# A change to a kernel

A Trainium2 kernel in raw Bass. Each change is traced through the code before it is run; then its result is given, and at the end why.

## The inputs

From the reference program:

~~~python
D_MODEL = 1024
BATCH = 1
SEQ = 1024
DEPTH = 2
HEAD_DIM = 64
N_RET_HEADS = 6
N_GM_HEADS = 4
N_FOX_HEADS = 6
D_RET = N_RET_HEADS * HEAD_DIM
D_GM = N_GM_HEADS * HEAD_DIM
D_FOX = N_FOX_HEADS * HEAD_DIM
D_MIX = D_RET + D_GM + D_FOX
CHUNK = 128
D_FF = 2816
CONV_W = 3
ROPE_BASE = 10000.0
EPS = 1e-6
NEG_INF = -1e30
SPLIT_SIZES = (D_RET, D_RET, D_RET, D_RET, D_GM, D_GM, D_FOX, D_FOX, D_FOX, N_FOX_HEADS)
D_IN = sum(SPLIT_SIZES)
kernel_name = "hybrid_retention_gmlp_fox_block"
_drawn_inputs = setup_inputs
def setup_inputs(seed: int = 0) -> dict:
    key = jax.random.key(seed)
    ks = jax.random.split(key, 20)
    L, D = DEPTH, D_MODEL
    def nrm(k, shape, s):
        return jax.random.normal(k, shape, jnp.float32) * s
    return {
        "x": nrm(ks[0], (BATCH, SEQ, D), 1.0),
        "c": nrm(ks[1], (BATCH, D), 1.0),
        "ada_w": nrm(ks[2], (L, D, 6 * D), 0.5 * D ** -0.5),
        "ada_b": nrm(ks[3], (L, 6 * D), 0.02),
        "norm1_g": 1.0 + nrm(ks[4], (L, D), 0.02),
        "w_in": nrm(ks[5], (L, D, D_IN), D ** -0.5),
        "ret_norm_g": 1.0 + nrm(ks[6], (L, N_RET_HEADS, HEAD_DIM), 0.02),
        "gm_ln_g": 1.0 + nrm(ks[7], (L, D_GM), 0.02),
        "gm_ln_b": nrm(ks[8], (L, D_GM), 0.02),
        "gm_ws": nrm(ks[9], (L, N_GM_HEADS, CHUNK, CHUNK), CHUNK ** -0.5),
        "gm_bs": 1.0 + nrm(ks[10], (L, N_GM_HEADS, CHUNK), 0.02),
        "fox_qn_g": 1.0 + nrm(ks[11], (L, HEAD_DIM), 0.02),
        "fox_kn_g": 1.0 + nrm(ks[12], (L, HEAD_DIM), 0.02),
        "fox_bf": jax.random.uniform(ks[13], (L, N_FOX_HEADS), jnp.float32, 2.0, 6.0),
        "w_o": nrm(ks[14], (L, D_MIX, D), D_MIX ** -0.5),
        "norm2_g": 1.0 + nrm(ks[15], (L, D), 0.02),
        "w_up": nrm(ks[16], (L, D, 2 * D_FF), D ** -0.5),
        "conv_w": nrm(ks[17], (L, CONV_W, 2 * D_FF), CONV_W ** -0.5),
        "conv_b": nrm(ks[18], (L, 2 * D_FF), 0.02),
        "w_down": nrm(ks[19], (L, D_FF, D), D_FF ** -0.5),
    }
def setup_inputs(seed=0):
    import zlib
    import numpy as np
    out = dict(_drawn_inputs(seed))
    spreads = {}
    factors = {'norm1_g': 6.683,
     'ret_norm_g': 8.0,
     'gm_ln_g': 8.0,
     'gm_ln_b': 8.0,
     'gm_bs': 8.0,
     'fox_qn_g': 8.0,
     'fox_kn_g': 8.0,
     'norm2_g': 6.637,
     'conv_b': 7.145}
    for name, (base, spread) in spreads.items():
        noise = np.random.default_rng([zlib.crc32(name.encode()), seed]).standard_normal(out[name].shape)
        drawn = base * np.exp(spread * noise) if base else spread * noise
        out[name] = __import__('jax').numpy.asarray(drawn.astype(out[name].dtype))
    for name, factor in factors.items():
        out[name] = (out[name] * factor).astype(out[name].dtype)
    return out
~~~

## The kernel

This version passes the check below. Parts that the changes do not touch are left out, as marked.

~~~python
from contextlib import ExitStack
import concourse.bass as bass
from concourse import mybir
import numpy as np
F32 = mybir.dt.float32
F32R = mybir.dt.float32r
BF16 = mybir.dt.bfloat16
ALU = mybir.AluOpType
ACT = mybir.ActivationFunctionType
AX = mybir.AxisListType
P = 128
D = 1024
S = 1024
L = 2
KT = D // P
TT = S // P
# ... lines 17 to 20 left out
DG = GH * DH
FF = 2816
FT = FF // P
GROUPS = (6, 5)
EPS = 1e-6
MROW, CROW = 96, 64
C3 = 3 * P
CV = DG + 6
# ... lines 29 to 31 left out
class Tally:
    ORDER = (("norm1", 1), ("gm", 1), ("pair", PAIRS - 1), ("last", 1), ("wo", 1), ("norm2", 1))
    ROUND = (("upF", 1), ("upA", GROUPS[0] - 1), ("dnA", KT // 2), ("upB", GROUPS[1]), ("dnB", KT // 2))
    def __init__(self, sem, unit=1, before=0, rounds=2, **per_trip):
        per_trip.setdefault("last", per_trip.get("pair", 0))
        per_trip.setdefault("upF", per_trip.get("upA", 0))
        self.rounds = rounds
        self.sem, self.n, self.unit, self.before = sem, per_trip, unit, before
        self.start, at = {}, 0
        for phase, trips in self.ORDER:
            self.start[phase] = at
            at += trips * per_trip.get(phase, 0)
        self.head, at = at, 0
        for phase, trips in self.ROUND:
            self.start[phase] = at
            at += trips * per_trip.get(phase, 0)
        self.round = at
        self.layer = self.head + rounds * self.round
    def at(self, pos, k=0):
        l, phase = pos[0], pos[1]
        base = self.start[phase] + k + self.before
        v = l * (self.layer * self.unit)
        if phase in ("upF", "upA", "dnA", "upB", "dnB"):
            base += self.head
            if self.rounds == 2:
                base += pos[2] * self.round
            trip = pos[3]
        else:
            trip = pos[2] if len(pos) > 2 else 0
        if self.n.get(phase, 0):
            v = v + trip * (self.n[phase] * self.unit)
        return v + (base * self.unit + (self.unit == 1))
def units():
    return [(h, g, j, max(0, j - 4 * g) * P) for h in range(2) for g in range(2) for j in range(4 * g + 4)]
def build(nc, t):
    ctx = ExitStack()
    with ctx:
        base = (nc.sbuf_base + 63) // 64 * 64
        top = [base]
        def at(name, shape, dt, offset):
            return nc.alloc_sbuf_tensor_at(name, shape, dt, offset=offset)
        def put(name, shape, dt=F32):
            size = int(np.prod(shape[1:])) * (2 if dt == BF16 else 4)
# ... lines 75 to 80 stand in the diff
        mixr = at("mixr", [P, KT, S], F32, hlo_at)
        WCOL = KT * C3
        whi_at, wlo_at = [], []
        whi, wlo, wraw = [], [], []
        for b in range(2):
            whi_at.append(top[0])
# ... lines 87 to 111 left out
        dots = put("dots", [P, 48])
        dot = put("dot", [P, 2])
        adab = put("adab", [P, L, 48])
        n1g = put("n1g", [P, L, KT])
        n2g = put("n2g", [P, L, KT])
        mcol = put("mcol", [P, 48])
# ... lines 118 to 136 left out
        e_at = top[0]
# ... lines 138 to 146 left out
        vg = at("vg", [P, TT, DG], F32, e_at)
        ug = at("ug", [P, TT, DG], F32, e_at + 8192)
# ... lines 149 to 165 left out
        rkT = at("rkT", [P, S], F32, e_at + 28672)
        sil = at("sil", [P, S], F32, e_at + 32768)
        qd = [at(f"qd{i}", [P, P], F32, e_at + 18432 + 512 * i) for i in range(2)]
        end = e_at + 36864
        fmix = at("fmix", [P, S], F32, end)
        sc = [at(f"sc{i}", [P, 2 * P], F32, o) for i, o in enumerate((e_at + 19456, end + 4096))]
# ... lines 172 to 181 stand in the diff
        mixd = nc.dram_tensor("mixd", [KT, P, S], F32, kind="Internal").ap()
        cumd = nc.dram_tensor("cumd", [6, S], F32, kind="Internal").ap()
        def sem(name):
            return ctx.enter_context(nc.semaphore(name))
        updn = dict(upF=0, upA=1, upB=1)
        dn = dict(upF=1, dnA=1, dnB=1)
        full = [Tally(sem(f"full{b}"), **n) for b, n in enumerate([
            dict(gm=5, pair=8, wo=4, **updn),
            dict(gm=5, pair=8),
            dict(gm=3, pair=22, wo=4, **updn),
            dict(gm=2, pair=11),
            dict(gm=3, pair=21, **dn),
# ... lines 194 to 196 left out
        free = [Tally(sem(f"free{b}"), **n) for b, n in enumerate([
# ... lines 198 to 202 left out
            dict(gm=2, pair=9),
# ... lines 204 to 213 stand in the diff
        sq_done = Tally(sem("sq_done"), before=8, rounds=1, wo=8, dnB=2)
        acc_step = Tally(sem("acc_step"), before=8, rounds=1, wo=8, dnB=2)
        rstd_done = Tally(sem("rstd_done"), norm1=1, norm2=1)
        h_full = Tally(sem("h_full"), norm1=8, norm2=8)
        h_hi = Tally(sem("h_hi"), norm1=8, norm2=8, wo=8)
# ... lines 219 to 228 stand in the diff
        fg_scaled = Tally(sem("fg_scaled"), gm=1)
        prep = Tally(sem("prep"), norm1=9)
        v_gelu = Tally(sem("v_gelu"), gm=8)
        ln_step = Tally(sem("ln_step"), gm=26)
        ln_rs = Tally(sem("ln_rs"), gm=2)
# ... lines 234 to 236 left out
        gate_s = Tally(sem("gate_s"), gm=3)
        cum_out = Tally(sem("cum_out"), 16, gm=1)
        fq_in = Tally(sem("fq_in"), pair=8)
        rq_in = Tally(sem("rq_in"), pair=8)
        f_sq = Tally(sem("f_sq"), pair=1)
        f_ss = Tally(sem("f_ss"), pair=1)
        f_rs = Tally(sem("f_rs"), pair=2)
# ... lines 244 to 270 left out
        def start_at_one(eng, *tallies):
            for tally in tallies:
                eng.sem_inc(tally.sem, 1)
        def own(eng):
            eng.sem_inc(passed[eng.engine], 1)
        def banks(lead):
            return ps[:, lead:lead + 2, :].rearrange("p b c -> p (b c)")
        def chunk(buf, cols, k):
            return buf[:, 0:k * cols].rearrange("p (k c) -> p k c", k=k)
        def mlp_phases(eng, l, j, up, down, between=None):
            for n, (phase_up, phase_dn) in enumerate((("upA", "dnA"), ("upB", "dnB"))):
# ... lines 282 to 287 left out
                if between is not None and n == 1 and j == 1:
                    between(l)
                with eng.Fori(0, KT // 2 - 1) as o:
# ... lines 291 to 301 stand in the diff
                sp.dma_start(dst.ap(), t[name]).then_inc(const_in, 16)
# ... lines 303 to 319 stand in the diff
                def pair(pos, p):
# ... lines 321 to 324 left out
                    sp.dma_start(chunk(wraw[0], C3, KT), t["w_mix"][l, 2 * p]).then_inc(w_raw[0].sem, 16)
                    sp.wait_ge(full[6].sem, full[6].at(pos))
                    own(sp)
                    sp.dma_start(chunk(wgraw, P, KT), t["w_gate"][l, p]).then_inc(wg_raw.sem, 16)
# ... lines 329 to 348 left out
                for k in MIX_EARLY:
# ... lines 350 to 375 stand in the diff
                            own(sp)
                            sp.wait_ge(full[4 + 2 * b].sem, full[4 + 2 * b].at(pos))
                            own(sp)
# ... lines 379 to 386 stand in the diff
            start_at_one(pool, prep, ws_mask)
            pool.memset(maskb.ap(), 0.0).then_inc(mask_zero, 1)
            pool.memset(maskT.ap(), 0.0).then_inc(mask_zero, 1)
            pool.dma_start(condb.ap(), t["c"].partition_broadcast(P)).then_inc(c_in.sem, 16)
# ... lines 391 to 396 left out
            with pool.Fori(0, L) as l:
                n1 = (l, "norm1")
# ... lines 399 to 446 left out
                    pool.wait_ge(cum_out.sem, cum_out.at((l, "pair", 0)))
# ... lines 448 to 470 left out
                pool.dma_start(condo.ap(), t["c"].partition_broadcast(P)).then_inc(c_in.sem, 16)
                pool.wait_ge(pv_done.sem, pv_done.at(wo))
# ... lines 473 to 479 stand in the diff
            pool.wait_ge(free[4].sem, free[4].at(end))
# ... lines 481 to 485 left out
        def _(pe):
# ... lines 487 to 490 left out
            def tokens(b, cols, pos, n0):
                hi, lo = chunk(whi[b], cols, KT), chunk(wlo[b], cols, KT)
# ... lines 493 to 511 left out
            def norm(pos, acc, sq):
                pe.wait_ge(free[6].sem, free[6].at(pos))
                pe.wait_ge(free[7].sem, free[7].at(pos))
                pe.wait_ge(acc_step.sem, acc_step.at(pos))
                for s in range(2):
                    pe.matmul(ps[:, 6 + s, :], ones.ap(), acc[:, s * HALF:(s + 1) * HALF], start=True, stop=False)
                pe.wait_ge(sq_done.sem, sq_done.at(pos))
                for s in range(2):
                    mm = pe.matmul(ps[:, 6 + s, :], ones.ap(), sq[1][:, s * HALF:(s + 1) * HALF], start=False, stop=True)
                mm.then_inc(full[6].sem, 1)
            start_at_one(pe, *full, pv_done, y_done, sc_second)
            pe.wait_ge(const_in, 16 * NCONST)
            pe.wait_ge(mask_set, 2)
# ... lines 525 to 535 stand in the diff
                        mm = three(ps[:, i, 0:CV], hhi[:, k, i * P:(i + 1) * P], hlo[:, k, i * P:(i + 1) * P],
                                   hi[:, k, :], lo[:, k, :], k == 0, k == KT - 1)
# ... lines 538 to 572 left out
                    pe.wait_ge(prep.sem, prep.at((l, "norm1"), 9))
# ... lines 574 to 680 left out
                for o in range(KT):
                    lead = 2 * (o % 2)
                    b, c, first, cols = ((0, o, 0, C3), (1, o - 3, 0, C3), (0, o - 6, 4, 2 * P))[o // 3]
                    pe.wait_ge(free[lead].sem, free[lead].at(wo, o // 2))
                    if o % 3 == 0:
                        pe.wait_ge(w_lo[b].sem, w_lo[b].at(wo, first + 4))
                    def ready(k):
                        pe.wait_ge(h_lo.sem, h_lo.at(wo, MIX_ORDER.index(k) + 1))
                    features(lead, chunk(whi[b], cols, KT)[:, :, c * P:(c + 1) * P],
                             chunk(wlo[b], cols, KT)[:, :, c * P:(c + 1) * P], hhi, hlo, MIX_ORDER, ready if o == 0 else None)
                norm((l, "norm2"), acc2, sq2)
# ... lines 692 to 698 stand in the diff
                            if lead == 0:
                                features(*w[b])
                        if lead:
                            for k in range(KT):
                                pe.wait_ge(h_lo.sem, h_lo.at((l, "norm2"), k + 1))
                                for b in range(2):
                                    features(*w[b], part=(k,), done=(k == KT - 1))
                    def down(pos, n, o, following):
                        for b in range(2):
                            pe.wait_ge(w_lo[b].sem, w_lo[b].at(pos, 1))
                            pe.wait_ge(free[4 + 2 * b].sem, free[4 + 2 * b].at(pos))
                            def ready(k):
                                pe.wait_ge(g_lo.sem, g_lo.at((l, ("upF", "upB")[n], j, 0), k + 1))
# ... lines 712 to 715 left out
        def _(act):
            def split_hi(b, pos, pieces, size, k=0, raw=0):
                act.wait_ge(w_raw[b].sem, w_raw[b].at(pos, raw + 1))
# ... lines 719 to 724 stand in the diff
                act.activation(rstd.ap(), banks(6), ACT.Ln, scale=1.0 / D, bias=epsc.ap()).then_inc(free[6].sem, 1)
                act.wait_ge(free[6].sem, free[6].at(pos, 1))
                act.activation(rstd.ap(), rstd.ap(), ACT.Exp, scale=-0.5).then_inc(rstd_done.sem, 1)
                for k in range(KT):
# ... lines 729 to 747 stand in the diff
                    act.wait_ge(full[i].sem, full[i].at(gm, 1))
                    act.activation(vg[:, i, :], ps[:, i, 0:DG], ACT.Gelu_apprx_tanh).then_inc(v_gelu.sem, 1)
                for i in range(TT):
                    act.wait_ge(full[i % 2].sem, full[i % 2].at(gm, i // 2 + 2))
                    act.activation(ug[:, i, :], ps[:, i % 2, 0:DG], ACT.Gelu_apprx_tanh).then_inc(free[i % 2].sem, 1)
                    if i == 3:
                        act.wait_ge(ln_step.sem, ln_step.at(gm, 16))
                        act.activation(lnrs.ap(), lnmv[:, :, 1], ACT.Ln, bias=epsc.ap()).then_inc(ln_rs.sem, 1)
# ... lines 756 to 771 left out
                    act.wait_ge(prep.sem, prep.at((l, "norm1"), 9))
# ... lines 773 to 789 left out
                    act.wait_ge(fg_scaled.sem, fg_scaled.at((l, "gm"), 1))
# ... lines 791 to 832 left out
                act.copy(hhi[:, MIX_ORDER[7], :], ry.ap()).then_inc(h_hi.sem, 1)
                act.wait_ge(c_in.sem, c_in.at(wo, 1))
                act.activation(condo.ap(), condo.ap(), ACT.Silu).then_inc(cond_done.sem, 1)
                for o in range(KT):
                    act.wait_ge(free[2 * (o % 2)].sem, free[2 * (o % 2)].at(wo, o // 2 + 1))
                    if o >= 2:
                        act.wait_ge(acc_step.sem, acc_step.at(wo, o))
# ... lines 840 to 846 stand in the diff
                for j in range(2):
# ... lines 848 to 857 stand in the diff
                                act.wait_ge(g_lo.sem, g_lo.at(pos))
                            act.activation(y.ap(), banks(lead + 2 * b), ACT.Identity, bias=cb[:, bass.ds(f, 1), b],
# ... lines 860 to 872 stand in the diff
                                split_block(b, following)
                        for b in range(2 * n * j):
                            act.wait_ge(free[4 + 2 * b].sem, free[4 + 2 * b].at(pos, 1))
                            act.wait_ge(acc_step.sem, acc_step.at(pos, b))
                            act.activation(sq1[b].ap(), x[:, bass.ds(2 * o + b, 1), :].rearrange("p a s -> p (a s)"),
                                           ACT.Square).then_inc(sq_done.sem, 1)
                    mlp_phases(act, l, j, up, down)
        @block.vector
        def _(dve):
            def split_lo(b, pos, pieces, size, k=0):
                n = size // pieces
                for i in range(pieces):
                    dve.wait_ge(w_hi[b].sem, w_hi[b].at(pos, k + i + 1))
# ... lines 886 to 891 stand in the diff
                for k in range(KT + 1):
                    if k < KT:
                        if k >= 2:
                            dve.wait_ge(h_lo.sem, h_lo.at(pos, k - 1))
                        dve.scalar_tensor_tensor(hf[k % 2].ap(), x[:, k, :], mcol[:, scale + k:scale + k + 1], rstd.ap(),
                                                 ALU.mult, ALU.mult).then_inc(h_full.sem, 1)
                    if k > 0:
                        m = k - 1
                        dve.wait_ge(h_hi.sem, h_hi.at(pos, m + 1))
                        dve.scalar_tensor_tensor(hlo[:, m, :], hf[m % 2].ap(), mcol[:, shift + m:shift + m + 1],
                                                 hhi[:, m, :].bitcast(F32), ALU.add, ALU.subtract).then_inc(h_lo.sem, 1)
            def add_squares(acc, slot, step_pos, k, sq_pos, n):
                dve.wait_ge(sq_done.sem, sq_done.at(sq_pos, n))
                dve.wait_ge(acc_step.sem, acc_step.at(step_pos, k - 1))
# ... lines 906 to 923 stand in the diff
                dve.wait_ge(sq_done.sem, k + 2)
                dve.wait_ge(acc_step.sem, k + 2)
                dve.tensor_tensor(acc1.ap(), acc1.ap(), sq1[k % 2].ap(), ALU.add).then_inc(acc_step.sem, 1)
            with dve.Fori(0, L) as l:
                n1 = (l, "norm1")
# ... lines 929 to 942 stand in the diff
                    dve.wait_ge(v_gelu.sem, v_gelu.at(gm, i + 1))
                    dve.tensor_copy(fl[:, i, :], ps[:, i, DG:CV]).then_inc(free[i].sem, 1)
                    dve.bn_stats(lnst[:, i, :], vg[:, i, :]).then_inc(ln_step.sem, 1)
# ... lines 946 to 949 left out
                dve.wait_ge(ln_rs.sem, ln_rs.at(gm, 2))
# ... lines 951 to 980 left out
                def pair(pos, p, following, last):
                    dve.wait_ge(wg_hi.sem, wg_hi.at(pos, 1))
                    dve.tensor_tensor(wglo.ap(), wgraw.ap(), wghi[:, :].bitcast(F32), ALU.subtract).then_inc(wg_lo.sem, 1)
                    dve.wait_ge(prep.sem, prep.at((l, "norm1"), 9))
# ... lines 985 to 1038 left out
                    for n, (h, g) in enumerate(((0, 0), (0, 1), (1, 0), (1, 1))):
# ... lines 1040 to 1042 left out
                        if n:
                            before = (free[6].sem, free[6].at(pos, 2)), (free[7].sem, free[7].at(pos, 1)), \
# ... lines 1045 to 1081 left out
                    if last:
                        for n, k in enumerate(MIX_ORDER[:7]):
                            dve.wait_ge(h_hi.sem, h_hi.at(following, n + 1))
                            raw = fmix.ap() if n == 6 else mixr[:, k, :]
# ... lines 1086 to 1096 left out
                pair((l, "last"), PAIRS - 1, wo, True)
                dve.wait_ge(h_hi.sem, h_hi.at(wo, 8))
# ... lines 1099 to 1104 stand in the diff
                    dve.wait_ge(full[lead].sem, full[lead].at(wo, o // 2 + 1))
                    dve.scalar_tensor_tensor(x[:, o, :], banks(lead), mcol[:, 16 + o:17 + o], x[:, o, :], ALU.mult, ALU.add)\
                        .then_inc(free[lead].sem, 1)
                    if o == 4:
# ... lines 1109 to 1139 stand in the diff
                                w = cw[:, bass.ds(f, 1), b, 2 - tap:3 - tap].rearrange("p a b -> p (a b)")
                                dve.scalar_tensor_tensor(y[:, tap:S], banks(lead + 2 * b)[:, 0:S - tap], w, y[:, tap:S],
# ... lines 1142 to 1148 stand in the diff
                        dve.tensor_tensor(ya.ap(), ya.ap(), yb.ap(), ALU.mult).then_inc(g_full.sem, 1)
                        dve.wait_ge(g_hi.sem, g_hi.at(pos, 1))
                        dve.tensor_tensor(glo[:, bass.ds(i, 1), :].rearrange("p a s -> p (a s)"), ya.ap(),
# ... lines 1152 to 1157 stand in the diff
                            dve.wait_ge(free[4 + 2 * b].sem, free[4 + 2 * b].at(pos))
# ... lines 1159 to 1174 stand in the diff
                                add_squares(acc1, sq1[1], pos, 3, pos, 2)
# ... lines 1176 to 1179 left out
def tables():
# ... lines 1181 to 1189 left out
    blocks = np.zeros((P, P), f)
    blocks[:DH, :DH] = blocks[DH:, DH:] = 1.0
    pair = lambda a: np.repeat(a.reshape(PAIRS, 2), DH, axis=1)
# ... lines 1193 to 1200 left out
def layout(v):
    c = np.ascontiguousarray
    cols = lambda a: c(a.reshape(L, -1, P).transpose(2, 0, 1))
# ... lines 1204 to 1207 left out
    ug, vg = w[:, :, u0:u0 + DG], w[:, :, u0 + DG:u0 + 2 * DG]
    f0 = u0 + 2 * DG
    qf, kf, vf = (w[:, :, f0 + n * df:f0 + (n + 1) * df] for n in range(3))
    ff = w[:, :, f0 + 3 * df:]
    parts = lambda a: c(a.reshape(L, KT, P, -1).transpose(0, 2, 1, 3))
    wo = v["w_o"]
# ... lines 1214 to 1218 left out
    mix += [parts(wo[:, :, 0:C3]), parts(wo[:, :, C3:2 * C3])]
    up = v["w_up"].reshape(L, KT, P, 2, FT, P).transpose(0, 4, 3, 2, 1, 5)
    down = v["w_down"].reshape(L, 2, sum(GROUPS), P, KT, P)
    down = down.transpose(0, 1, 4, 3, 2, 5)
    ada = v["ada_w"].transpose(0, 2, 1).reshape(L, 48, P, D)
# ... lines 1224 to 1232 stand in the diff
        w_up=c(up), w_dnA=c(down[:, :, :, :, :GROUPS[0]]), w_dnB=c(down[:, :, :, :, GROUPS[0]:]),
        conv_w=c(v["conv_w"].reshape(L, 3, 2, FT, P).transpose(0, 4, 3, 2, 1)),
        conv_b=c(v["conv_b"].reshape(L, 2, FT, P).transpose(0, 3, 2, 1)),
        ret_g=c(v["ret_norm_g"].reshape(L, PAIRS, P).transpose(0, 2, 1)),
        fox_g=c(np.stack([v["fox_qn_g"], v["fox_kn_g"]], axis=2)),
# ... lines 1238 to 1254 left out
~~~

## The check

Each version is built for the chip and then run in the instruction-level simulator with its race detector on. The run must end, and the outputs must be finite and agree with the reference within bounds. A version can fail by a data race, a semaphore race, a deadlock, NaN or inf, wrong values, a read of memory that it has not written, or a refusal by the build. The simulator fills memory that was never written with NaN and refuses most reads of bytes that still belong to an earlier tile. The race detector takes semaphore waits and drains, with what follows from them, as order. Queue order serves between TensorE's matmuls and transposes, except in the row-tile case below; on another engine it does not order a compute instruction's write after an earlier compute instruction's read, whatever the distance. It also counts as data races, when nothing orders them, two engines on one PSUM bank and 32-partition quadrant, reads included; two matmuls from different row tiles of one tiling mode into one bank and quadrant; and two Pool instructions in which different Q7 cores both read or both write the same 16 partitions, the cores being counted from each operand's start partition. A wait on an engine's compute instruction covers its earlier compute instructions. Most reads of SBUF or PSUM bytes last written under another tensor's name are refused, padding included.

## Change 1, to the kernel above

~~~diff
--- before.py
+++ after.py
@@ -75,6 +75,7 @@
             o = top[0]
             top[0] = o + (size + 31) // 32 * 32
             return at(name, shape, dt, o)
+        hhi_at = top[0]
         hhi = put("hhi", [P, KT, S], F32R)
         hlo_at = top[0]
         hlo = put("hlo", [P, KT, S], F32R)
@@ -172,10 +173,17 @@
         mrow = at("mrow", [16, P], F32, end + 4096)
         assert end + 5120 <= nc.sbuf_usable_end, (end + 5120, nc.sbuf_usable_end)
         condb = at("condb", [P, D], F32, e_at)
-        adat = [at(f"adat{i}", [P, D], F32, e_at + 4096 * (i + 1)) for i in range(4)]
+        adat = [at(f"adat{i}", [P, 4, D], F32, hhi_at + 16384 * i) for i in range(4)]
         condo = at("condo", [P, D], F32, g_at)
         adao = [at(f"adao{i}", [P, D], F32, o) for i, o in enumerate((g_at + 4096, *(e_at + 24576 + 4096 * i for i in range(3))))]
-        condm = at("condm", [P, D], F32, whi_at[0] + 8192)
+        condm = at("condm", [P, D], F32, wlo_at[1] + 8192)
+        fhi = at("fhi", [P, P * KT], F32R, whi_at[0] + 8192)
+        flo = at("flo", [P, P * KT], F32R, wlo_at[0] + 8192)
+        fraw = at("fraw", [P, P * KT], F32, wlo_at[0] + 8192)
+        ghi_at = 4 * (KT * C3 - KT * CV)
+        gvhi = at("gvhi", [P, KT * CV], F32R, whi_at[0] + ghi_at)
+        gvlo = at("gvlo", [P, KT * CV], F32R, wlo_at[0] + ghi_at)
+        gvraw = at("gvraw", [P, KT * CV], F32, wlo_at[0] + ghi_at)
         adam = [at(f"adam{i}", [P, D], F32, wlo_at[i] + 4096) for i in range(2)]
         ps = ctx.enter_context(nc.psum_tensor("ps", [P, 8, HALF], F32))
         xs = nc.dram_tensor("xs", [KT, P, S], F32, kind="Internal").ap()
@@ -204,10 +212,13 @@
             dict(norm1=1, gm=2, pair=2, norm2=1, **dn),
             dict(gm=1, pair=1)])]
         blocks = dict(upA=1, dnA=1, upB=1, dnB=1)
-        w_raw = [Tally(sem("w_raw0"), 16, gm=1, pair=1, wo=2, **blocks),
+        w_raw = [Tally(sem("w_raw0"), 16, pair=1, wo=2, **blocks),
                  Tally(sem("w_raw1"), 16, gm=1, pair=1, wo=1, **blocks)]
-        w_hi = [Tally(sem("w_hi0"), gm=4, pair=4, wo=8, **blocks), Tally(sem("w_hi1"), gm=4, pair=4, wo=4, **blocks)]
-        w_lo = [Tally(sem("w_lo0"), gm=4, pair=4, wo=8, **blocks), Tally(sem("w_lo1"), gm=4, pair=4, wo=4, **blocks)]
+        w_hi = [Tally(sem("w_hi0"), pair=4, wo=8, **blocks), Tally(sem("w_hi1"), gm=4, pair=4, wo=4, **blocks)]
+        w_lo = [Tally(sem("w_lo0"), pair=4, wo=8, **blocks), Tally(sem("w_lo1"), gm=4, pair=4, wo=4, **blocks)]
+        gv_raw = Tally(sem("gv_raw"), 16, before=1, norm2=1)
+        gv_hi = Tally(sem("gv_hi"), before=4, norm2=4)
+        gv_lo = Tally(sem("gv_lo"), before=4, norm2=4)
         wg_raw = Tally(sem("wg_raw"), 16, pair=1)
         wg_hi = Tally(sem("wg_hi"), pair=1)
         wg_lo = Tally(sem("wg_lo"), pair=1)
@@ -219,10 +230,10 @@
         h_lo = Tally(sem("h_lo"), norm1=8, norm2=8, wo=8)
         c_in = Tally(sem("c_in"), 16, before=1, wo=1, norm2=1)
         cond_done = Tally(sem("cond_done"), before=1, wo=1, norm2=1)
-        ada_in = [Tally(sem(f"ada_in{i}"), 16, before=6, wo=6, dnA=int(i < 2), dnB=int(i == 1)) for i in range(4)]
-        ada_dot = Tally(sem("ada_dot"), before=24, wo=24, dnA=2, dnB=1)
-        dot_kept = Tally(sem("dot_kept"), dnA=2, dnB=1)
-        mod_ready = Tally(sem("mod_ready"), norm1=2, wo=2)
+        ada_in = [Tally(sem(f"ada_in{i}"), 16, before=1, wo=8, dnA=int(i == 0), dnB=int(i == 1)) for i in range(4)]
+        ada_dot = Tally(sem("ada_dot"), before=16, wo=32, dnA=1, dnB=1)
+        dot_kept = Tally(sem("dot_kept"), dnA=1, dnB=1)
+        mod_ready = Tally(sem("mod_ready"), norm1=2, wo=3)
         x_saved = Tally(sem("x_saved"), 16, norm1=8)
         x_back = Tally(sem("x_back"), 16, wo=8)
         par_in = Tally(sem("par_in"), 16, norm1=9)
@@ -291,11 +302,14 @@
                     down((l, phase_dn, j, o), n, o, (l, phase_dn, j, o + 1))
                 o = KT // 2 - 1
                 down((l, phase_dn, j, o), n, o, (l, "upB", j, 0) if n == 0 else (l, "upF", 1, 0) if j == 0 else None)
-        def ada_tile_of(j, n, o, i):
-            return 12 * j + (2 * o + i if n == 0 else 8 + o)
+        def block_of(regular, first, b, pos):
+            return (first if pos[1] == "upF" and b == 0 else regular[b]), P
         block = ctx.enter_context(nc.Block())
         @block.sync
         def _(sp):
+            for g in range(4):
+                sp.dma_start(adat[g].ap(), t["ada_next"][L - 1, 4 * g:4 * g + 4].rearrange("n p d -> p n d"))\
+                    .then_inc(ada_in[g].sem, 16)
             for k, name in enumerate(("ident", "ones", "bones", "cos", "sin", "decay", "qdec", "kdec", "cdec")):
                 dst = dict(ident=ident, ones=ones, bones=bones, cos=cos, sin=sin, decay=decay, qdec=qdec,
                            kdec=kdec, cdec=cdec)[name]
@@ -303,17 +317,11 @@
             sp.dma_start(n1g.ap(), t["norm1_g"]).then_inc(const_in, 16)
             sp.dma_start(n2g.ap(), t["norm2_g"]).then_inc(const_in, 16)
             sp.dma_start(adab.ap(), t["ada_b"]).then_inc(const_in, 16)
-            for n in range(24):
-                if n >= 4:
-                    sp.wait_ge(ada_dot.sem, n - 2)
-                sp.dma_start(adat[n % 4].ap(), t["ada_next"][L - 1, n]).then_inc(ada_in[n % 4].sem, 16)
+            sp.dma_start(chunk(gvraw, CV, KT), t["w_gv_next"][L - 1]).then_inc(gv_raw.sem, 16)
             with sp.Fori(0, L) as l:
                 n1 = (l, "norm1")
                 sp.wait_ge(ada_dot.sem, ada_dot.at(n1))
                 own(sp)
-                sp.wait_ge(full[4].sem, full[4].at(n1))
-                own(sp)
-                sp.dma_start(chunk(wraw[0], CV, KT), t["w_gv"][l]).then_inc(w_raw[0].sem, 16)
                 sp.wait_ge(full[6].sem, full[6].at(n1))
                 own(sp)
                 sp.dma_start(chunk(wraw[1], DG, KT), t["w_gu"][l]).then_inc(w_raw[1].sem, 16)
@@ -350,26 +358,33 @@
                     sp.dma_start(mixr[:, k, :], mixd[k]).then_inc(mix_in.sem, 16)
                 sp.wait_ge(r_mix.sem, r_mix.at(pos))
                 own(sp)
-                for n in range(24):
+                for n in range(32):
                     if n >= 4:
                         sp.wait_ge(ada_dot.sem, ada_dot.at(pos, n - 3))
                         own(sp)
                     sp.dma_start(adao[n % 4].ap(), t["ada_rest"][l, n]).then_inc(ada_in[n % 4].sem, 16)
-                    if n == 9:
+                    if n == 16:
                         sp.wait_ge(full[0].sem, full[0].at(pos, 2))
                         own(sp)
                         sp.dma_start(chunk(wraw[0], 2 * P, KT), t["w_o2"][l]).then_inc(w_raw[0].sem, 16)
-                sp.wait_ge(full[2].sem, full[2].at((l, "norm2")))
-                own(sp)
                 for j in range(2):
                     def up(pos, n, i, following):
                         f = j * sum(GROUPS) + n * GROUPS[0] + i
                         for b in range(2):
-                            sp.wait_ge(full[2 * b].sem, full[2 * b].at(pos))
-                            own(sp)
-                            sp.wait_ge(full[4 + 2 * b].sem, full[4 + 2 * b].at(pos))
-                            own(sp)
-                            sp.dma_start(chunk(wraw[b], P, KT), t["w_up"][l, f, b]).then_inc(w_raw[b].sem, 16)
+                            if pos[1] == "upF" and j == 0:
+                                sp.wait_ge(full[2].sem, full[2].at((l, "wo"), 3))
+                                own(sp)
+                            else:
+                                if n == j == 0:
+                                    sp.wait_ge(full[2].sem, full[2].at((l, "norm2")))
+                                    own(sp)
+                                sp.wait_ge(full[2 * b].sem, full[2 * b].at(pos))
+                                own(sp)
+                                down_pos = (l, "upF", j, 0) if n == 0 and b == 0 else pos
+                                sp.wait_ge(full[4 + 2 * b].sem, full[4 + 2 * b].at(down_pos))
+                                own(sp)
+                            sp.dma_start(chunk(*block_of(wraw, fraw, b, pos), KT), t["w_up"][l, f, b])\
+                                .then_inc(w_raw[b].sem, 16)
                     def down(pos, n, o, following):
                         for b in range(2):
                             sp.wait_ge(full[2 * b].sem, full[2 * b].at(pos))
@@ -379,8 +394,9 @@
                             sp.dma_start(chunk(wraw[b], P, GROUPS[n]), t[("w_dnA", "w_dnB")[n]][l, j, 2 * o + b]).then_inc(w_raw[b].sem, 16)
                         sp.wait_ge(ada_dot.sem, ada_dot.at(pos))
                         own(sp)
-                        for i in range(n, 2):
-                            sp.dma_start(adam[i].ap(), t["ada_next"][l, ada_tile_of(j, n, o, i)]).then_inc(ada_in[i].sem, 16)
+                        sp.dma_start(adam[n].ap(), t["ada_next"][l, 8 * j + 4 * n + o]).then_inc(ada_in[n].sem, 16)
+                        if n * j == 1 and following is None:
+                            sp.dma_start(chunk(gvraw, CV, KT), t["w_gv_next"][l]).then_inc(gv_raw.sem, 16)
                     mlp_phases(sp, l, j, up, down)
         @block.gpsimd
         def _(pool):
@@ -473,7 +489,7 @@
                 own(pool)
                 for k in range(KT):
                     pool.dma_start(x[:, k, :], xs[k]).then_inc(x_back.sem, 16)
-                pool.wait_ge(full[0].sem, full[0].at(wo, 2))
+                pool.wait_ge(full[2].sem, full[2].at(wo, 3))
                 own(pool)
                 pool.dma_start(condm.ap(), t["c"].partition_broadcast(P)).then_inc(c_in.sem, 16)
             end = (L, "norm1")
@@ -525,11 +541,11 @@
             with pe.Fori(0, L) as l:
                 norm((l, "norm1"), acc1, sq1)
                 gm = (l, "gm")
-                hi, lo = chunk(whi[0], CV, KT), chunk(wlo[0], CV, KT)
+                hi, lo = chunk(gvhi, CV, KT), chunk(gvlo, CV, KT)
                 for k in range(KT):
                     pe.wait_ge(h_lo.sem, h_lo.at((l, "norm1"), k + 1))
                     if k % 2 == 0:
-                        pe.wait_ge(w_lo[0].sem, w_lo[0].at(gm, k // 2 + 1))
+                        pe.wait_ge(gv_lo.sem, gv_lo.at(gm, k // 2 - 3))
                     for i in range(TT):
                         if k == 0:
                             pe.wait_ge(free[i].sem, free[i].at(gm))
@@ -692,7 +708,8 @@
                 for j in range(2):
                     def up(pos, n, i, following):
                         lead = 4 if pos[1] == "upF" else 0
-                        w = [(lead + 2 * b, chunk(whi[b], P, KT), chunk(wlo[b], P, KT), hhi, hlo, range(KT)) for b in range(2)]
+                        w = [(lead + 2 * b, chunk(*block_of(whi, fhi, b, pos), KT), chunk(*block_of(wlo, flo, b, pos), KT), hhi, hlo,
+                              range(KT)) for b in range(2)]
                         for b in range(2):
                             pe.wait_ge(w_lo[b].sem, w_lo[b].at(pos, 1))
                             pe.wait_ge(free[lead + 2 * b].sem, free[lead + 2 * b].at(pos))
@@ -719,6 +736,11 @@
                 n = size // pieces
                 for i in range(pieces):
                     act.copy(whi[b][:, i * n:(i + 1) * n], wraw[b][:, i * n:(i + 1) * n]).then_inc(w_hi[b].sem, 1)
+            def split_gv_hi(l):
+                act.wait_ge(gv_raw.sem, gv_raw.at((l, "gm")))
+                n = KT * CV // 4
+                for i in range(4):
+                    act.copy(gvhi[:, i * n:(i + 1) * n], gvraw[:, i * n:(i + 1) * n]).then_inc(gv_hi.sem, 1)
             def norm(pos, shift, before_stats):
                 before_stats()
                 act.wait_ge(full[6].sem, full[6].at(pos, 1))
@@ -729,19 +751,20 @@
                     act.wait_ge(h_full.sem, h_full.at(pos, k + 1))
                     act.activation(hhi[:, k, :], hf[k % 2].ap(), ACT.Identity, bias=mcol[:, shift + k:shift + k + 1])\
                         .then_inc(h_hi.sem, 1)
-            start_at_one(act, *w_hi, wg_hi, sq_done, rstd_done, h_hi, v_gelu, ln_rs, gate_s, fq_in, rq_in, f_sq, f_rs,
+            start_at_one(act, *w_hi, gv_hi, wg_hi, sq_done, rstd_done, h_hi, v_gelu, ln_rs, gate_s, fq_in, rq_in, f_sq, f_rs,
                          r_sq, r_rs, y_lin, y_silu, g_hi, cond_done)
             act.wait_ge(c_in.sem, 16)
             act.activation(condb.ap(), condb.ap(), ACT.Silu).then_inc(cond_done.sem, 1)
             act.wait_ge(x_in, 16)
             act.wait_ge(once, 3)
+            split_gv_hi(0)
             for k in range(KT):
                 if k >= 2:
                     act.wait_ge(acc_step.sem, k + 1)
                 act.activation(sq1[k % 2].ap(), x[:, k, :], ACT.Square).then_inc(sq_done.sem, 1)
             with act.Fori(0, L) as l:
                 n1 = (l, "norm1")
-                norm(n1, 0, lambda: split_hi(0, (l, "gm"), 4, KT * CV))
+                norm(n1, 0, lambda: None)
                 gm = (l, "gm")
                 split_hi(1, gm, 4, KT * DG)
                 for i in range(TT):
@@ -840,7 +863,10 @@
                     act.activation(sq2[o % 2].ap(), x[:, o, :], ACT.Square).then_inc(sq_done.sem, 1)
                     if o == 3:
                         split_hi(0, wo, 4, KT * 2 * P, raw=1)
-                norm((l, "norm2"), 24, lambda: [split_hi(b, (l, "upF", 0, 0), 1, KT * P) for b in range(2)])
+                act.wait_ge(w_raw[0].sem, w_raw[0].at((l, "upF", 0, 0), 1))
+                act.copy(fhi.ap(), fraw.ap()).then_inc(w_hi[0].sem, 1)
+                split_hi(1, (l, "upF", 0, 0), 1, KT * P)
+                norm((l, "norm2"), 24, lambda: None)
                 act.wait_ge(c_in.sem, c_in.at((l, "norm2"), 1))
                 act.activation(condm.ap(), condm.ap(), ACT.Silu).then_inc(cond_done.sem, 1)
                 act.wait_ge(par_in.sem, par_in.at(n1, 9))
@@ -848,10 +874,14 @@
                     def split_block(b, pos):
                         if pos is not None:
                             g = {"upF": KT, "upA": KT, "upB": KT, "dnA": GROUPS[0], "dnB": GROUPS[1]}[pos[1]]
-                            split_hi(b, pos, 1, g * P)
+                            act.wait_ge(w_raw[b].sem, w_raw[b].at(pos, 1))
+                            hi, raw = block_of(whi, fhi, b, pos)[0], block_of(wraw, fraw, b, pos)[0]
+                            act.copy(hi[:, 0:g * P], raw[:, 0:g * P]).then_inc(w_hi[b].sem, 1)
                     def up(pos, n, i, following):
                         f = j * sum(GROUPS) + n * GROUPS[0] + i
                         lead = 4 if pos[1] == "upF" else 0
+                        if lead:
+                            split_block(0, following)
                         for b, y in enumerate((ya, yb)):
                             act.wait_ge(full[lead + 2 * b].sem, full[lead + 2 * b].at(pos, 1))
                             if b == 0:
@@ -860,13 +890,16 @@
                                            scale=cw[:, bass.ds(f, 1), b, 2:3].rearrange("p a b -> p (a b)"))\
                                 .then_inc(y_lin.sem, 1)
                             if b == 0:
-                                split_block(b, following)
+                                if not lead:
+                                    split_block(b, following)
                                 act.wait_ge(free[lead].sem, free[lead].at(pos, 1))
                                 act.activation(ya.ap(), ya.ap(), ACT.Silu).then_inc(y_silu.sem, 1)
                         act.wait_ge(g_full.sem, g_full.at(pos, 1))
                         act.copy(ghi[:, bass.ds(i, 1), :].rearrange("p a s -> p (a s)"), ya.ap()).then_inc(g_hi.sem, 1)
                         split_block(1, following)
                     def down(pos, n, o, following):
+                        if following is None:
+                            split_gv_hi(l + 1)
                         for b in range(2):
                             if following is not None:
                                 act.wait_ge(full[4 + 2 * b].sem, full[4 + 2 * b].at(pos, 1))
@@ -886,6 +919,12 @@
                     c = slice(i * n, (i + 1) * n)
                     dve.tensor_tensor(wlo[b][:, c], wraw[b][:, c], whi[b][:, c].bitcast(F32), ALU.subtract)\
                         .then_inc(w_lo[b].sem, 1)
+            def split_gv_lo(l):
+                n = KT * CV // 4
+                for i in range(4):
+                    c = slice(i * n, (i + 1) * n)
+                    dve.wait_ge(gv_hi.sem, gv_hi.at((l, "gm"), i - 3))
+                    dve.tensor_tensor(gvlo[:, c], gvraw[:, c], gvhi[:, c].bitcast(F32), ALU.subtract).then_inc(gv_lo.sem, 1)
             def norm(pos, shift, scale, before_stats):
                 before_stats()
                 dve.wait_ge(rstd_done.sem, rstd_done.at(pos, 1))
@@ -906,18 +945,20 @@
                 dve.tensor_tensor(acc.ap(), acc.ap(), slot.ap(), ALU.add).then_inc(acc_step.sem, 1)
             start_at_one(dve, *free, *w_lo, wg_lo, acc_step, h_full, h_lo, mod_ready, fg_scaled, ln_step, gate_v, f_ss, f_norm,
                          neg_max, den_inv, rot_step, qd_done, r_mix, st_half, y_cv, g_full, g_lo)
-            start_at_one(dve, ada_dot, dot_kept)
+            start_at_one(dve, gv_lo, ada_dot, dot_kept)
             dve.memset(epsc.ap(), EPS).then_inc(once, 1)
             dve.memset(state[0].ap(), 0.0).then_inc(once, 1)
             dve.memset(state[1].ap(), 0.0).then_inc(once, 1)
             dve.memset(fss.ap(), 0.0).then_inc(once, 1)
             dve.wait_ge(cond_done.sem, 2)
-            for n in range(24):
-                dve.wait_ge(ada_in[n % 4].sem, 16 * (n // 4 + 1))
-                dve.tensor_tensor_reduce(adat[n % 4].ap(), adat[n % 4].ap(), condb.ap(), 1.0, 0.0, ALU.mult, ALU.add,
-                                         dots[:, n:n + 1]).then_inc(ada_dot.sem, 1)
+            for n in range(16):
+                if n % 4 == 0:
+                    dve.wait_ge(ada_in[n // 4].sem, 16)
+                dve.tensor_tensor_reduce(adat[n // 4][:, n % 4, :], adat[n // 4][:, n % 4, :], condb.ap(), 1.0, 0.0,
+                                         ALU.mult, ALU.add, dots[:, n:n + 1]).then_inc(ada_dot.sem, 1)
+            split_gv_lo(0)
             dve.wait_ge(const_in, 16 * NCONST)
-            dve.wait_ge(ada_dot.sem, 25)
+            dve.wait_ge(ada_dot.sem, 17)
             dve.wait_ge(mask_set, 2)
             dve.memset(acc1.ap(), 0.0).then_inc(acc_step.sem, 1)
             for k in range(KT - 1):
@@ -929,14 +970,14 @@
                 dve.wait_ge(free[4].sem, free[4].at(n1))
                 dve.wait_ge(free[6].sem, free[6].at(n1))
                 dve.wait_ge(dot_kept.sem, dot_kept.at(n1))
-                dve.tensor_tensor(mcol[:, 0:24], dots[:, 0:24], adab[:, bass.ds(l, 1), 0:24].rearrange("p a c -> p (a c)"),
+                dve.tensor_tensor(mcol[:, 0:16], dots[:, 0:16], adab[:, bass.ds(l, 1), 0:16].rearrange("p a c -> p (a c)"),
                                   ALU.add).then_inc(mod_ready.sem, 1)
                 dve.wait_ge(mod_ready.sem, mod_ready.at(n1, 1))
                 dve.scalar_tensor_tensor(mcol[:, 8:16], mcol[:, 8:16], 1.0,
                                          n1g[:, bass.ds(l, 1), :].rearrange("p a c -> p (a c)"), ALU.add, ALU.mult)\
                     .then_inc(mod_ready.sem, 1)
                 dve.wait_ge(mod_ready.sem, mod_ready.at(n1, 2))
-                norm(n1, 0, 8, lambda: split_lo(0, (l, "gm"), 4, KT * CV))
+                norm(n1, 0, 8, lambda: None)
                 gm = (l, "gm")
                 split_lo(1, gm, 4, KT * DG)
                 for i in range(TT):
@@ -1099,6 +1140,17 @@
                 dve.tensor_tensor(hlo[:, MIX_ORDER[7], :], ry.ap(), hhi[:, MIX_ORDER[7], :].bitcast(F32), ALU.subtract)\
                     .then_inc(h_lo.sem, 1)
                 dve.memset(acc2.ap(), 0.0).then_inc(acc_step.sem, 1)
+                def modulation(n0, n1):
+                    for n in range(n0, n1):
+                        dve.wait_ge(ada_in[n % 4].sem, ada_in[n % 4].at(wo, n // 4 + 1))
+                        dve.tensor_tensor_reduce(adao[n % 4].ap(), adao[n % 4].ap(), condo.ap(), 1.0, 0.0, ALU.mult, ALU.add,
+                                                 dots[:, 16 + n:17 + n]).then_inc(ada_dot.sem, 1)
+                dve.wait_ge(cond_done.sem, cond_done.at(wo, 1))
+                modulation(0, KT)
+                dve.wait_ge(ada_dot.sem, ada_dot.at(wo, KT))
+                dve.tensor_tensor(mcol[:, 16:24], dots[:, 16:24],
+                                  adab[:, bass.ds(l, 1), 16:24].rearrange("p a c -> p (a c)"), ALU.add).then_inc(mod_ready.sem, 1)
+                dve.wait_ge(mod_ready.sem, mod_ready.at(wo, 1))
                 dve.wait_ge(x_back.sem, x_back.at(wo, 8))
                 for o in range(KT):
                     lead = 2 * (o % 2)
@@ -1109,31 +1161,34 @@
                         split_lo(0, wo, 4, KT * 2 * P, k=4)
                     if o > 0:
                         add_squares(acc2, sq2[(o - 1) % 2], wo, o + 1, wo, o)
-                    if o == 0:
-                        dve.wait_ge(cond_done.sem, cond_done.at(wo, 1))
-                    for n in range(4 * o, min(4 * o + 4, 24)):
-                        dve.wait_ge(ada_in[n % 4].sem, ada_in[n % 4].at(wo, n // 4 + 1))
-                        dve.tensor_tensor_reduce(adao[n % 4].ap(), adao[n % 4].ap(), condo.ap(), 1.0, 0.0, ALU.mult, ALU.add,
-                                                 dots[:, 24 + n:25 + n]).then_inc(ada_dot.sem, 1)
+                    modulation(KT + 4 * o, min(KT + 4 * o + 4, 32))
                     if o == 6:
-                        dve.wait_ge(ada_dot.sem, ada_dot.at(wo, 24))
+                        dve.wait_ge(ada_dot.sem, ada_dot.at(wo, 32))
                         dve.tensor_tensor(mcol[:, 24:48], dots[:, 24:48],
                                           adab[:, bass.ds(l, 1), 24:48].rearrange("p a c -> p (a c)"), ALU.add)\
                             .then_inc(mod_ready.sem, 1)
-                        dve.wait_ge(mod_ready.sem, mod_ready.at(wo, 1))
+                        dve.wait_ge(mod_ready.sem, mod_ready.at(wo, 2))
                         dve.scalar_tensor_tensor(mcol[:, 32:40], mcol[:, 32:40], 1.0,
                                                  n2g[:, bass.ds(l, 1), :].rearrange("p a c -> p (a c)"), ALU.add, ALU.mult)\
                             .then_inc(mod_ready.sem, 1)
-                dve.wait_ge(mod_ready.sem, mod_ready.at(wo, 2))
-                norm((l, "norm2"), 24, 32, lambda: [split_lo(b, (l, "upF", 0, 0), 1, KT * P) for b in range(2)])
+                dve.wait_ge(mod_ready.sem, mod_ready.at(wo, 3))
+                dve.wait_ge(w_hi[0].sem, w_hi[0].at((l, "upF", 0, 0), 1))
+                dve.tensor_tensor(flo.ap(), fraw.ap(), fhi[:, :].bitcast(F32), ALU.subtract).then_inc(w_lo[0].sem, 1)
+                split_lo(1, (l, "upF", 0, 0), 1, KT * P)
+                norm((l, "norm2"), 24, 32, lambda: None)
                 for j in range(2):
                     def split_block(b, pos):
                         if pos is not None:
                             g = {"upF": KT, "upA": KT, "upB": KT, "dnA": GROUPS[0], "dnB": GROUPS[1]}[pos[1]]
-                            split_lo(b, pos, 1, g * P)
+                            dve.wait_ge(w_hi[b].sem, w_hi[b].at(pos, 1))
+                            hi, lo, raw = (block_of(*x, b, pos)[0] for x in ((whi, fhi), (wlo, flo), (wraw, fraw)))
+                            dve.tensor_tensor(lo[:, 0:g * P], raw[:, 0:g * P], hi[:, 0:g * P].bitcast(F32), ALU.subtract)\
+                                .then_inc(w_lo[b].sem, 1)
                     def up(pos, n, i, following):
                         f = j * sum(GROUPS) + n * GROUPS[0] + i
                         lead = 4 if pos[1] == "upF" else 0
+                        if lead:
+                            split_block(0, following)
                         for b, y in enumerate((ya, yb)):
                             dve.wait_ge(y_lin.sem, y_lin.at(pos, b + 1))
                             for tap in (1, 2):
@@ -1142,7 +1197,7 @@
                                                          ALU.mult, ALU.add).then_inc((y_cv, free[lead + 2 * b])[tap - 1].sem, 1)
                                 if tap == 1:
                                     dve.wait_ge(y_cv.sem, y_cv.at(pos, b + 1))
-                            if b == 0:
+                            if b == 0 and not lead:
                                 split_block(b, following)
                         dve.wait_ge(y_silu.sem, y_silu.at(pos, 1))
                         dve.wait_ge(free[lead + 2].sem, free[lead + 2].at(pos, 1))
@@ -1152,6 +1207,15 @@
                                           ghi[:, bass.ds(i, 1), :].rearrange("p a s -> p (a s)").bitcast(F32), ALU.subtract).then_inc(g_lo.sem, 1)
                         split_block(1, following)
                     def down(pos, n, o, following):
+                        dve.wait_ge(cond_done.sem, cond_done.at((l, "norm2"), 1))
+                        dve.wait_ge(ada_in[n].sem, ada_in[n].at(pos, 1))
+                        dve.wait_ge(dot_kept.sem, dot_kept.at(pos))
+                        dve.tensor_tensor_reduce(adam[n].ap(), adam[n].ap(), condm.ap(), 1.0, 0.0, ALU.mult, ALU.add,
+                                                 dot[:, 0:1]).then_inc(ada_dot.sem, 1)
+                        dve.wait_ge(ada_dot.sem, ada_dot.at(pos, 1))
+                        dve.tensor_copy(dots[:, bass.ds(8 * j + 4 * n + o, 1)], dot[:, 0:1]).then_inc(dot_kept.sem, 1)
+                        if following is None:
+                            split_gv_lo(l + 1)
                         for b in range(2):
                             dve.wait_ge(full[4 + 2 * b].sem, full[4 + 2 * b].at(pos, 1))
                             xo = x[:, bass.ds(2 * o + b, 1), :].rearrange("p a s -> p (a s)")
@@ -1159,16 +1223,6 @@
                             dve.scalar_tensor_tensor(xo, banks(4 + 2 * b), mcol[:, bass.ds(2 * o + (40 + b), 1)], xo,
                                                      ALU.mult, ALU.add).then_inc(free[4 + 2 * b].sem, 1)
                             split_block(b, following)
-                        if j == 0 and n == 0 and isinstance(o, int) is False:
-                            dve.wait_ge(cond_done.sem, cond_done.at((l, "norm2"), 1))
-                        for i in range(n, 2):
-                            dve.wait_ge(ada_in[i].sem, ada_in[i].at(pos, 1))
-                            dve.wait_ge(dot_kept.sem, dot_kept.at(pos, i - n))
-                            dve.tensor_tensor_reduce(adam[i].ap(), adam[i].ap(), condm.ap(), 1.0, 0.0, ALU.mult, ALU.add,
-                                                     dot[:, i:i + 1]).then_inc(ada_dot.sem, 1)
-                            dve.wait_ge(ada_dot.sem, ada_dot.at(pos, i - n + 1))
-                            dve.tensor_copy(dots[:, bass.ds(ada_tile_of(j, n, o, i), 1)], dot[:, i:i + 1])\
-                                .then_inc(dot_kept.sem, 1)
                         if n * j == 1:
                             add_squares(acc1, sq1[0], pos, 2, pos, 1)
                             if following is not None:
@@ -1224,9 +1278,9 @@
     return dict(
         x=c(v["x"][0].T.reshape(KT, P, S).transpose(1, 0, 2)),
         c=c(v["c"][0]),
-        ada_next=c(np.roll(ada[:, :24], -1, axis=0)), ada_rest=c(ada[:, 24:]), ada_b=cols(v["ada_b"]),
+        ada_next=c(np.roll(ada[:, :16], -1, axis=0)), ada_rest=c(ada[:, 16:]), ada_b=cols(v["ada_b"]),
         norm1_g=cols(v["norm1_g"]), norm2_g=cols(v["norm2_g"]),
-        w_gv=parts(np.concatenate([vg, ff], axis=2)), w_gu=parts(ug),
+        w_gv_next=np.roll(parts(np.concatenate([vg, ff], axis=2)), -1, axis=0), w_gu=parts(ug),
         w_mix=c(np.stack(mix, axis=1)),
         w_gate=c(np.stack([parts(gr[:, :, p * P:(p + 1) * P]) for p in range(PAIRS)], axis=1)),
         w_o2=parts(wo[:, :, 2 * C3:]),
~~~

### Trace

1. Hunks in order.
- `hhi_at` is recorded. `adat` becomes four [P, 4, D] tiles over hhi/hlo. `condm` moves to wlo[1]+8192. New names `fhi/flo/fraw` and `gvhi/gvlo/gvraw` lie over slot 0.
- Tallies: `w_raw[0]`, `w_hi[0]`, `w_lo[0]` lose gm. `gv_raw/gv_hi/gv_lo` are new. `ada_in`, `ada_dot`, `dot_kept`, `mod_ready` are recounted.
- SP: 4 large modulation loads, the gv load up front, 32 rest tiles, `w_o2` at n == 16, first up blocks loaded earlier with new waits, one `adam` per down trip, gv reload on the last trip.
- Pool: `condm` waits `full[2]`. PE: gm reads gvhi/gvlo, upF reads fhi/flo.
- ACT and DVE: gv splits, separate upF splits, reordered block splits, 8 dots before the wo loop, the down dot moved first.
- Host: 16/32 split of ada, rolled `w_gv_next`.

2. Bytes. KT*S*4 = 32768, so hhi and hlo together hold 65536 = 4 × 16384, exactly the four `adat`. Slot 0 is 12288 bytes. KT*CV = 2096 elements = 8384 bytes, so `ghi_at` = 3904 and gv spans 3904..12288. `fhi` spans 8192..12288. Regular up blocks span 0..4096, down blocks 0..3072 or 0..2560, adam[0] 4096..8192. Hence gv overlaps up blocks, adam[0] and fraw, and each needs an order.

3. Does the preamble reuse hhi/hlo safely? DVE waits `ada_dot.sem, 17` (1 + 16 dots) before going on. ACT writes hhi only after `h_full`, a later DVE increment, and DVE's own hlo writes follow that wait. Each `ada_in[g]` gets one DMA and is waited at 16. No early touch of these bytes is seen.

4. gv counts. `gv_raw.at((l,"gm"))` = 16l + 16: one preamble load plus l reloads. `gv_hi.at(.., i-3)` = 4l + i + 2, which is 1 + 4l + (i+1). PE waits 4l + k//2 + 2 for k = 0, 2, 4, 6, and a piece is 524 = 2 × 262 elements, so each covers two k. The preamble source is `w_gv_next[L-1]` = layer 0; layer 0 reloads index 0 = layer 1. The counts agree.

5. Does the gv reload at dnB, j=1, o=3 hit live data? SP has passed `full[2 * b].at(pos)`, so upB matmuls that read 0..4096 are done. `ada_dot.at(pos)` covers every adam[0] dot. The dnB blocks stop at 2560. fraw's last readers preceded dnB. ACT's gvhi write waits `gv_raw`, and DVE's gvlo write waits `gv_hi`. The overlap is ordered.

6. Modulation counts. `ada_dot` layer = 32 + 2·8 = 48, and at n1 it is 17 + 48l. `ada_in[0]` at (dnA, j, o, 1) in layer 0 is 16(10 + 4j + o) = 1 + 8 + 4j + o + 1 loads. wo dots: 0..7 first, then 8+4o..11+4o, ending with 28..31 at o=5; o=6 waits 32. `mod_ready.at(wo,1)` = 5l + 4, after the start and three increments. `dots[:, 16+n]` reaches column 47. The down index 8j+4n+o reaches 15.

7. Could the moved dots deadlock? At n=31 SP waits 28 dots, which DVE finishes at o=4, after `split_lo(0, wo, 4, ..., k=4)`. That needs `w_o2`, issued at n=16 after PE's o=2; PE's o=2 needs only DVE's evacuation at o=0. In down, DVE's dot waits a load that SP issues after PE's preceding trip, whose weights DVE has already split. At the last trip SP issues adam and gv without waiting for that trip's dot. No cycle appears.

8. Is `w_raw[0]` still one load in flight at a time at the wo/up border? `w_o2` and fraw come first. By step 7 SP's 28-dot wait follows DVE's split of `w_o2`, which waited on ACT's split and its `w_raw` wait. So `w_o2` has landed before fraw is issued.

9. fraw and condm placement. Both wait `full[2].at(wo, 3)`, meaning o = 1, 3, 5 are done, so slot 1 is free. Slot 0 at o = 6, 7 reads only 0..8192, and fraw begins at 8192. The bytes are clear.

10. Now fraw followed by the first upA block. SP in upF, j=0, b=0 issues fraw with `.then_inc(w_raw[b].sem, 16)`. In the first upA trip, b=0, it waits `full[2].at((l, "norm2"))`, `full[0].at(pos)` and `full[4].at(down_pos)` with `down_pos = (l, "upF", j, 0)`, then issues wraw[0] on the same `w_raw[0].sem`. Does any of these imply that fraw landed?
- `full[2].at(norm2)` counts wo output up to o=7. PE reads wlo[0] 0..8192 there, never flo.
- `full[0]` has `upF=0`, so at the first upA trip it again means wo.
- `full[4]` is `dict(gm=3, pair=21, **dn)` with dn's `upF=1`; at position upF its value is the count before upF, reached in pair for j=0.

Nothing on SP between these two loads waits for `w_raw[0]`, `w_hi[0]` or upF's matmul. The old line used `full[4 + 2 * b].at(pos)` with pos in upA, which includes upF's increment and so implied the landing.

11. The waiter: ACT does `act.wait_ge(w_raw[0].sem, w_raw[0].at((l, "upF", 0, 0), 1))`, then `act.copy(fhi.ap(), fraw.ap())`. With B the count before fraw, the wait is for B+16. With both loads in flight, for example 9 engine increments from fraw and 7 from the upA block meet it. The Trainium skill's page on DMA states this case: two DMAs in flight sharing one semaphore let a wait pass early, and DMAs from one queue do not complete in order. The fraw read is then also unordered with its DMA.

12. Could time or position separate them? When fraw is issued PE is past o=5; the upA wait needs o=7, about two output blocks later. That is distance, not an order. At j=1 it recurs: fraw waits `full[0].at(pos)` and `full[4]` at upF, and the first upA block in slot 0 waits the same values. The b=1 load between them waits `full[2]` and `full[6]` at upF, which gives no landing of fraw either. In j=1 the two loads can be issued almost back to back.

13. Remaining places. In upF, ACT and DVE split upA's slot-0 block first; SP's b=0 load does not depend on upF's end, so no cycle. The b=1 upA load waits `full[6].at(pos)`, upF included, so `w_raw[1]` keeps one load in flight. SP's hidden waits before pair 0 cannot be read here.

14. Weighing: layout, counts and progress close. The open fault is `w_raw[0]`, where a wait for fraw can be met by the next block's increments, in both rounds of every layer. The associated unordered read of fraw is the same defect seen as data, but the shared count is met first. The forecast is a semaphore race.

Verdict before the run: it fails with a semaphore race (chance of passing: 14 in 100).

### Result

The version failed with a semaphore race.

~~~text
SemaphoreRace: Activation (I-7655) waits for semaphore $116 w_raw0 >= 96, which can be met by SP (I-635) (incremented it to 96) and also by SP (I-672) (incremented it to 112): on hardware the wait may pass after either.
~~~

## Trying a fix

Steps 10 and 11 found this fault. I-7655 is ACT's `w_raw0` wait for `fraw` at 96, I-635 is the `fraw` load and I-672 the first upA load, reaching 112. SP must see `fraw` land before issuing the latter, in both rounds, without waiting for upF's matmuls.

~~~diff
--- before.py
+++ after.py
@@ -382,4 +382,7 @@
                                 own(sp)
                                 down_pos = (l, "upF", j, 0) if n == 0 and b == 0 else pos
+                                if n == 0 and b == 0:
+                                    sp.wait_ge(w_raw[0].sem, w_raw[0].at(pos))
+                                    own(sp)
                                 sp.wait_ge(full[4 + 2 * b].sem, full[4 + 2 * b].at(down_pos))
                                 own(sp)
~~~

At the first upA trip `w_raw[0].at(pos)` counts `fraw`, so the next load's 16 are ordered after the 16 that ACT's wait counts. In later trips and at upF of round 1 it names loads already issued, so it adds no cycle. The early load and split remain. The remaining risk is a second fault behind this one, most likely in the reuse of slot 0 by the gv tiles or in an order resting on omitted lines. Chance of passing: 72 in 100.

The patched version passed the check.

The pass bears out the order that the added `w_raw[0]` wait supplies, and no second fault shows; the version was not run on a chip. It cures the fault and keeps the early `fraw` load. It gives up having that load and the first upA block's load in flight together, which a separate semaphore for `fraw` would allow. The loads that SP issues after this wait are held back with it.

## Why change 1 failed

A wait for at least a count is safe from an increment that it did not count if that increment is ordered after the wait or after the counted ones. In the base kernel `full[4 + 2 * b].at(pos)` at upA included upF's matmul, which needed the landed weights.

A chip could be harmed: the Trainium skill's DMA page reports stale data on trn2 when two DMAs in flight shared a semaphore. This kernel was not run there.

The trace in hindsight. The forecast before the change was run was right, and step 10 decided it by finding that no wait before the first upA load implies the landing of `fraw`. Step 13's "upF included" for `full[6]` rests on left-out tally lines, though the patched version keeps `w_raw[1]` with that wait and passed. The pass also settles the gv overlaps, the dot counts and the deadlock question as the check sees them. Step 12's recurrence at j=1 follows from the code; the message names only one pair of increments.

To carry over. When a prefetch is moved ahead by weakening a wait, check whether that wait also kept two DMAs on one completion semaphore from being in flight together. If it did, and a wait counts the earlier load but not the next one, give the prefetch its own semaphore, or issue the next load on the shared one only after something that implies the earlier load's landing: a wait for its count, or a step that follows the consumer's wait for it.
